# A change to a kernel

A Trainium2 kernel in raw Bass. Each change is traced through the code before it is run; then its result is given, and at the end why.

## The inputs

From the reference program:

~~~python
D_MODEL = 1024
BATCH = 1
SEQ = 128
DEPTH = 2
DEC_BATCH = 1
DEC_SEQ = 512
PAST_LEN = 128
GRID_W = 64
MIX_W = D_MODEL
HALF_W = MIX_W // 2
CONV_CH = HALF_W
CONV_K = 31
DIFF_HEADS = 4
DIFF_DH = HALF_W // (2 * DIFF_HEADS)
QK_W = DIFF_HEADS * 2 * DIFF_DH
AX_DIM = DIFF_DH // 2
ROPE_BASE = 10000.0
POOL_WINDOWS = (2, 4, 8, 16)
POOL_CH = HALF_W
POOL_GC = POOL_CH // len(POOL_WINDOWS)
SCONV_CH = HALF_W
SCONV_K = 3
N_GROUPS = 4
EXPERTS_PER_GROUP = 8
N_EXPERTS = N_GROUPS * EXPERTS_PER_GROUP
TOP_K = 2
EXPERT_HIDDEN = D_MODEL // 2
MOE_BLOCK = 128
Q_BLOCK = 128
N_EVEN = (DEPTH + 1) // 2
N_ODD = DEPTH // 2
N_ATTN_LAYERS = N_EVEN
EVEN_IN = 2 * CONV_CH + 3 * QK_W
ODD_IN = POOL_CH + 3 * SCONV_CH
EPS = 1e-6
kernel_name = 'hybrid_prefix_diffusion_step'
~~~

The reference program's inputs, by name, type and shape:

~~~text
x_prompt: float32 [1, 128, 1024]
x_sample: float32 [1, 512, 1024]
cache_k: float32 [1, 1, 128, 4, 2, 64]
cache_v: float32 [1, 1, 128, 4, 128]
c: float32 [1, 1024]
c_ctx: float32 [1024]
w_ada: float32 [2, 1024, 6144]
b_ada: float32 [2, 6144]
g_norm1: float32 [2, 1024]
g_norm2: float32 [2, 1024]
g_final: float32 [1024]
w_in_e: float32 [1, 1024, 2560]
conv_a_w: float32 [1, 31, 512]
conv_a_b: float32 [1, 512]
ln_a_g: float32 [1, 512]
ln_a_b: float32 [1, 512]
lam_q1: float32 [1, 64]
lam_k1: float32 [1, 64]
lam_q2: float32 [1, 64]
lam_k2: float32 [1, 64]
subln_g: float32 [1, 128]
w_out_e: float32 [1, 1024, 1024]
w_in_o: float32 [1, 1024, 2048]
pool_w: float32 [1, 4, 128, 128]
pool_scale: float32 [1, 512]
conv_d_w: float32 [1, 3, 512]
w_out_o: float32 [1, 1024, 1024]
w_router_g: float32 [2, 1024, 4]
b_router_g: float32 [2, 4]
w_router_e: float32 [2, 4, 1024, 8]
b_router_e: float32 [2, 4, 8]
w_gate: float32 [2, 32, 1024, 512]
w_up: float32 [2, 32, 1024, 512]
w_down: float32 [2, 32, 512, 1024]
~~~

## The kernel

This version passes the check below. Parts that the changes do not touch are left out, as marked.

~~~python
import math
from contextlib import ExitStack
import numpy as np
import concourse.bass as bass
from concourse import mybir
D, TOK, NT, DC = 1024, 640, 5, 8
NS, NP = 512, 128
HALF, HC = 512, 4
HEADS, DH, PAST = 4, 64, 128
TAPS, GRID_W, AX = 31, 64, 32
NG, EPG = 4, 8
NE = NG * EPG
HID = 512
CAP = 80
OVER = (2 * TOK) // (CAP + 1)
NBLK = NE + OVER
MORE = -(-TOK // CAP) - 1
NOROW = 65536.0
EPS = 1e-6
LAM_INIT = 0.8 - 0.6 * math.exp(-0.3 * 0)
SLOT = 4096
WINDOWS = (2, 4, 8, 16)
def shape_constants():
    inv = (np.float32(10000.0) ** (-np.arange(0, AX, 2, dtype=np.float32) / np.float32(AX))).astype(np.float32)
    pos = np.arange(NS)
    ar = (pos // GRID_W).astype(np.float32)[:, None] * inv[None]
    ac = (pos % GRID_W).astype(np.float32)[:, None] * inv[None]
    ang = np.concatenate([ar, ar, ac, ac], axis=1).T
    ang = np.concatenate([ang, ang], axis=0).astype(np.float32)
    rot = np.zeros((128, 128), np.float32)
    for m in range(128):
        if m % 32 < 16:
            rot[m + 16, m] = -1.0
        else:
            rot[m - 16, m] = 1.0
    strict = np.triu(np.ones((128, 128), np.float32), 1)
    square = np.concatenate([np.eye(128, dtype=np.float32), np.ones((128, 128), np.float32), strict, rot,
                             np.cos(ang), np.sin(ang)], axis=1)
    counts = np.zeros((HC, TOK), np.float32)
    for g, w in enumerate(WINDOWS):
        for start, n in ((0, NS), (NS, NP)):
            p = np.arange(n)
            counts[g, start:start + n] = 1.0 / (np.minimum(p + w // 2 - 1, n - 1) - np.maximum(p - w // 2, 0) + 1)
    iotas = np.concatenate([np.arange(NG) - 100, np.arange(EPG) - 100, np.arange(NE), np.arange(CAP),
                            np.arange(NBLK), np.arange(OVER)]).astype(np.float32)
    rows = np.zeros((128, 2, 2, NT), np.float32)
    tok = np.arange(NT)[None] * 128 + np.arange(128)[:, None]
    for k in range(2):
        rows[:, 0, k] = tok - NOROW
        rows[:, 1, k] = 2 * tok + k - NOROW
    return {"const_square": square, "const_counts": counts.reshape(-1), "const_iotas": iotas,
            "const_rows": rows.reshape(128, -1)}
def build(nc, a, out):
    f32, i32 = mybir.dt.float32, mybir.dt.int32
    ALU, ACT, AX_X = mybir.AluOpType, mybir.ActivationFunctionType, mybir.AxisListType.X
    SP, PE, DVE, POOL, ACTE = (mybir.EngineType.SP, mybir.EngineType.PE, mybir.EngineType.DVE,
                               mybir.EngineType.Pool, mybir.EngineType.Activation)
    ctx = ExitStack()
    with ctx:
        def sb(name, cols, dt=f32):
            return ctx.enter_context(nc.sbuf_tensor(name, [128, cols], dt))
        X = sb("x_residual", NT * D)[:, :].rearrange("p (t d) -> p t d", t=NT)
        BC = sb("gates_by_token", 4 * D)[:, :].rearrange("p (q c d) -> p q c d", q=2, c=2)
        RING = sb("weight_ring", 6 * SLOT)
        SQ = sb("square_consts", 4 * 128 + 2 * NS)
        ident, ones, strict, rot = (SQ[:, i * 128:(i + 1) * 128] for i in range(4))
        cos, sin = SQ[:, 512:512 + NS], SQ[:, 512 + NS:512 + 2 * NS]
        NIO = NG + EPG + NE + CAP + NBLK + OVER
        IO = sb("iotas", NIO)
        o = 0
        iota = {}
        for n, w in (("g", NG), ("e", EPG), ("E", NE), ("c", CAP), ("b", NBLK), ("o", OVER)):
            iota[n] = IO[:, o:o + w]
            o += w
        ROWS = sb("row_numbers", 20)[:, :].rearrange("p (s k t) -> p s k t", s=2, k=2)
# ... lines 76 to 86 left out
        MOD = sb("modulation_T", 2 * 96)[:, :].rearrange("p (l c s) -> p l c s", l=2, c=48)
        SC1 = sb("scale1_T", 32)[:, :].rearrange("p (l k s) -> p l k s", l=2, k=8)
        SC2 = sb("scale2_T", 32)[:, :].rearrange("p (l k s) -> p l k s", l=2, k=8)
        WR = sb("router_weights", 2 * DC * 36)[:, :].rearrange("p (l k n) -> p l k n", l=2, k=DC)
        BR = sb("router_bias", 72)[:, :].rearrange("p (l n) -> p l n", l=2)
# ... lines 92 to 99 left out
        IDX = sb("row_index_table", 2 * NBLK, i32)
        NBK = sb("further_blocks", 1 + OVER, i32)
        GI = [sb(f"gather_rows_{i}", 1, i32) for i in range(2)]
        SI = [sb(f"scatter_rows_{i}", 1, i32) for i in range(2)]
        SCR_N = 16128
        SCR = sb("scratch", SCR_N)
        def scr(at, n):
            assert at + n <= SCR_N
            return SCR[:, at:at + n]
        def slot(s):
            return RING[:, s * SLOT:(s + 1) * SLOT]
        free45 = RING[:, 4 * SLOT:6 * SLOT]
        hT = scr(0, DC * TOK).rearrange("p (k t) -> p k t", k=DC)
        XN = free45[:, 0:NT * D].rearrange("p (t d) -> p t d", t=NT)
# ... lines 114 to 116 left out
        V = scr(10240, NT * HALF).rearrange("p (t n) -> p t n", t=NT)
        KC = scr(12800, HALF)
        kcT = scr(13312, HALF).rearrange("p (h t) -> p h t", h=HC)
        VC = scr(13824, HALF)
        GA = scr(14336, TOK)
        SG = scr(14976, TOK)
        AT = scr(14336, 2 * TOK).rearrange("p (u t) -> p u t", u=2)
        RQ = scr(15616, NS)
        LAMV = scr(15616, 4 * DH)
        UPW, UOW = 15 * 3 + TOK, 15 + TOK
        UP = free45[:, 0:HC * UPW].rearrange("p (j w) -> p j w", j=HC)
        UO = free45[:, HC * UPW:HC * (UPW + UOW)].rearrange("p (j w) -> p j w", j=HC)
        assert HC * (UPW + UOW) + HC * TOK <= 2 * SLOT
        catU = free45[:, HC * (UPW + UOW):HC * (UPW + UOW) + HC * TOK].rearrange("p (j t) -> p j t", j=HC)
        QC = catU[:, 0, 0:NS]
        MU, RS = free45[:, 0:UOW], free45[:, UOW:2 * UOW]
        SQB = [free45[:, (2 + i) * UOW:(3 + i) * UOW] for i in range(2)]
        PR = scr(0, 4 * TOK).rearrange("p (u c t) -> p u c t", u=2, c=2)
        OR = scr(2560, NT * HALF).rearrange("p (t n) -> p t n", t=NT)
        oT = scr(5120, HC * TOK).rearrange("p (h t) -> p h t", h=HC)
        XPW = 8 * 3 + TOK
        TPW = 3 + TOK
        CNT = scr(5120, HC * TOK).rearrange("p (j t) -> p j t", j=HC)
        XP = scr(7680, XPW)
        PS2 = [scr(8400 + 700 * i, XPW) for i in range(2)]
        HD = scr(9800, TOK)
        CG = scr(10440, TOK)
        TP = scr(11080, TPW)
        CA = scr(11730, TPW)
        BG = scr(12380, TOK)
        DP = scr(13024, HC * TOK).rearrange("p (j t) -> p j t", j=HC)
        PW = scr(15584, HC * 128).rearrange("p (j e) -> p j e", j=HC)
        CAT = free45[:, 0:DC * TOK].rearrange("p (k t) -> p k t", k=DC)
        TMP = [scr(14336, 512)]
# ... lines 151 to 153 left out
        XG = [scr(8192 + D * i, D) for i in range(2)]
        XGT = [scr(10240 + DC * CAP * i, DC * CAP) for i in range(2)]
        HIDT = [scr(11520 + HC * CAP * i, HC * CAP) for i in range(2)]
        SIL = scr(12160, HC * CAP)
        YR = [scr(12480 + D * i, D) for i in range(2)]
        POSH = scr(10240, 10 * CAP).rearrange("p (a c) -> p a c", a=10)
        VAL = scr(10240 + 10 * CAP, 10 * 2 * NBLK).rearrange("p (a s b) -> p a s b", a=10, s=2)
        RT = 14528
        BOTH_AT = RT + 25
        YB = [scr(2 * D * i, 2 * D) for i in range(2)]
        GF = scr(4096, D)
        PB = [ctx.enter_context(nc.psum_tensor(f"psum_pair_{n}", [128, 1024], f32)) for n in "ABCD"]
        A_, B_, C_, D_ = range(4)
        HALVES = PB[B_][:, :].rearrange("p (h c) -> p h c", h=2)
        h2_dram = nc.dram_tensor("h2_rows", [TOK, D], f32, kind="Internal").ap()
        y_dram = nc.dram_tensor("expert_rows", [2 * TOK, D], f32, kind="Internal").ap()
        sems = {}
        def sig(name, *at):
            key = "_".join([name, *map(str, at)])
            if key not in sems:
                sems[key] = ctx.enter_context(nc.semaphore(key))
            return sems[key]
# ... lines 176 to 179 left out
        def ada_pages(l, lo, hi):
            w = a["w_ada"][l].rearrange("(k p) n -> p k n", p=128)
            return [(("ada", l, c), w[:, :, c * 512:(c + 1) * 512]) for c in range(lo, hi)]
        def in_pages(tag, w, n):
            w = w.rearrange("(k p) n -> p k n", p=128)
            return [((tag, c), w[:, :, c * 512:(c + 1) * 512]) for c in range(n)]
# ... lines 186 to 199 left out
        def page(eng, name):
            s, n = page_at[name]
            eng.wait_ge(slot_full[s], 16 * n)
            return slot(s).rearrange("p (k n) -> p k n", k=DC)
        def free_page(ins, name):
            ins.then_inc(slot_free[page_at[name][0]], 1)
        uses, count = {}, [0] * 4
        def put(pair, *name):
            uses[name] = (pair, count[pair])
            count[pair] += 1
        def put_ab(names):
            for i, n in enumerate(names):
                put(i % 2, *n)
        UNITS = [(t, h) for t in range(4) for h in range(HEADS)] + [(4, h) for h in range(HEADS)]
# ... lines 214 to 228 left out
        def put_tail(l):
            put_ab([("bc", l, q, c) for q in range(4) for c in range(2)])
            for i in range(2 * NT):
                put((C_, D_)[i % 2], "out", l, i)
            put_ab([("h2T", l, t) for t in range(NT)])
            put(C_, "logit", l)
            put(D_, "rank", l), put(D_, "table", l)
# ... lines 236 to 241 left out
        def fill(eng, *name):
            p, n = uses[name]
            if n:
                eng.wait_ge(psum_taken[p], n)
            return PB[p]
        def filled(ins, *name):
            ins.then_inc(psum_ready[uses[name][0]], 1)
        def take(eng, *name):
            p, n = uses[name]
            eng.wait_ge(psum_ready[p], n + 1)
            return PB[p]
        def took(ins, *name):
            ins.then_inc(psum_taken[uses[name][0]], 1)
        def after(eng, *name):
            p, n = uses[name]
            eng.wait_ge(psum_taken[p], n + 1)
        def chain(eng, name):
            s, n = sig(name), [0]
            def link(ins):
                ins.then_inc(s, 1)
                n[0] += 1
                eng.wait_ge(s, n[0])
            return link
        def cond_of(t):
            return 0 if t < 4 else 1
        block = ctx.enter_context(nc.Block())
        @block.sync
        def _(sp):
# ... lines 270 to 272 left out
            for l in range(2):
# ... lines 274 to 283 left out
                def gate_page(w, e):
                    return w[bass.ds(e, 1)].rearrange("a (p k) n -> p (a k n)", k=DC)
                def down_page(e):
                    return wd[bass.ds(e, 1)].rearrange("a (j p) n -> (a p) j n", p=128)
# ... lines 288 to 302 left out
                expert(1, 1, True)
                with nc.Fori(1, NE // 2, engines=(SP,)) as it:
                    for par in range(2):
                        expert(2 * it + par, par, False)
                sp.wait_ge(sig("routed", l), 1)
                nb = sp.value_load(NBK[0:1, 0:1], min_val=0, max_val=OVER)
                with nc.Fori(0, OVER, engines=(SP,)) as i:
                    with sp.If(nb > i):
                        e = sp.value_load(NBK[0:1, bass.ds(i + 1, 1)], min_val=0, max_val=NE - 1)
# ... lines 312 to 315 left out
                        sp.wait_ge(sig("more_down", l), i + 1)
                        sp.sem_inc(sig("more_slots_back", l), 1)
        @block.gpsimd
        def _(pool):
            link = chain(pool, "pool_step")
            for k in (6, 7):
                after(pool, "hT", 0, k)
            for j in range(HC):
                for at in (0, 15 + NS, 30 + TOK):
                    ins = pool.memset(UP[:, j, at:at + 15], 0.0)
            link(ins)
            for j in range(HC):
                after(pool, "ga", j)
                after(pool, "gb", j)
                pool.tensor_tensor(UP[:, j, 15:15 + NS], GA[:, 0:NS], SG[:, 0:NS], ALU.mult)
                pool.tensor_tensor(UP[:, j, 30 + NS:30 + TOK], GA[:, NS:], SG[:, NS:], ALU.mult).then_inc(sig("u_ready"), 1)
            n = 0
            for name, dst in (("q", qT), ("k", kT)):
                for j in range(HC):
                    n += 1
                    after(pool, "rot", name, j)
                    pool.tensor_tensor(QC, dst[:, j, 0:NS], cos, ALU.mult)
                    link(pool.tensor_tensor(RQ, RQ, sin, ALU.mult))
                    pool.tensor_tensor(dst[:, j, 0:NS], QC, RQ, ALU.add).then_inc(sig("roped"), 1)
            for l in range(2):
                if l == 1:
                    pool.wait_ge(sig("combined", 0), 1)
                    for at in (0, 8 + NS, 16 + TOK):
                        pool.memset(XP[:, at:at + 8], 0.0)
                    for at in (0, 1 + NS, 2 + TOK):
                        ins = pool.memset(TP[:, at:at + 1], 0.0)
                    ins.then_inc(sig("pads_zero"), 1)
                pool.wait_ge(sig("mixer_out_done", l), 1)
                pool.wait_ge(sig("x_mixed", l), 2 * NT)
                pool.memset(XG[0], 0.0)
                link(pool.memset(XG[1], 0.0))
                pool.wait_ge(sig("routed", l), 1)
                pool.wait_ge(sig("h2_stored", l, 0), 16 * ((NT + 1) // 2))
                pool.wait_ge(sig("h2_stored", l, 1), 16 * (NT // 2))
                gathered = [sig("gathered", l, i) for i in range(2)]
                scattered = [sig("scattered", l, i) for i in range(2)]
                copied = sig("rows_copied", l)
                def gather(b, par, turns, steps):
                    pool.tensor_copy(GI[par][0:CAP, :], IDX[0:CAP, bass.ds(b, 1)]).then_inc(copied, 1)
                    pool.wait_ge(copied, steps)
                    if turns is not None:
                        pool.wait_ge(sig("x_turned", l), turns)
                    pool.sem_inc(sig("gather_issued", l), 1)
                    pool.indirect_dma_start(XG[par][0:CAP, :], None, h2_dram, bass.IndirectOffsetOnAxis(GI[par][0:CAP, :], 0),
                                            bounds_check=TOK - 1, oob_is_err=False).then_inc(gathered[par], 16)
                def scatter(b, par, before, steps):
                    if before is not None:
                        pool.wait_ge(scattered[par], before)
                    pool.sem_inc(sig("scatter_issued", l), 1)
                    pool.tensor_copy(SI[par][0:CAP, :], IDX[0:CAP, bass.ds(b + NBLK, 1)]).then_inc(copied, 1)
                    pool.wait_ge(copied, steps)
                    pool.wait_ge(sig("y_left", l), b + 1)
                    pool.wait_ge(sig("y_right", l), b + 1)
                    pool.sem_inc(sig("scatter_issued", l), 1)
                    pool.indirect_dma_start(y_dram, bass.IndirectOffsetOnAxis(SI[par][0:CAP, :], 0), YR[par][0:CAP, :], None,
                                            bounds_check=2 * TOK - 1, oob_is_err=False).then_inc(scattered[par], 16)
                gather(0, 0, None, 1)
                gather(1, 1, None, 2)
                scatter(0, 0, None, 3)
                gather(2, 0, 1, 4)
                scatter(1, 1, None, 5)
                with nc.Fori(1, NE // 2 - 1, engines=(POOL,)) as it:
                    for par in range(2):
                        b = 2 * it + par
                        gather(b + 1, 1 - par, b, 4 * it + 2 * par + 2)
                        scatter(b, par, 16 * it, 4 * it + 2 * par + 3)
                gather(NE - 1, 1, NE - 2, 2 * NE - 2)
                scatter(NE - 2, 0, 8 * NE - 16, 2 * NE - 1)
                scatter(NE - 1, 1, 8 * NE - 16, 2 * NE)
                for i in range(2):
                    pool.wait_ge(scattered[i], 8 * NE)
                nb = pool.value_load(NBK[0:1, 0:1], min_val=0, max_val=OVER)
                with nc.Fori(0, OVER, engines=(POOL,)) as i:
                    with pool.If(nb > i):
                        pool.tensor_copy(GI[0][0:CAP, :], IDX[0:CAP, bass.ds(i + NE, 1)])
                        pool.tensor_copy(SI[0][0:CAP, :], IDX[0:CAP, bass.ds(i + NE + NBLK, 1)]).then_inc(sig("more_copied", l), 1)
                        pool.wait_ge(sig("more_copied", l), i + 1)
                        pool.sem_inc(sig("gather_issued", l), 1)
                        pool.indirect_dma_start(XG[0][0:CAP, :], None, h2_dram, bass.IndirectOffsetOnAxis(GI[0][0:CAP, :], 0),
                                                bounds_check=TOK - 1, oob_is_err=False).then_inc(sig("more_gathered", l), 16)
                        pool.wait_ge(sig("more_left", l), i + 1)
                        pool.wait_ge(sig("more_right", l), i + 1)
                        pool.sem_inc(sig("scatter_issued", l), 1)
                        pool.indirect_dma_start(y_dram, bass.IndirectOffsetOnAxis(SI[0][0:CAP, :], 0), YR[0][0:CAP, :], None,
                                                bounds_check=2 * TOK - 1, oob_is_err=False).then_inc(sig("more_scattered", l), 16)
                        pool.wait_ge(sig("more_scattered", l), 16 * i + 16)
                        pool.sem_inc(sig("more_done", l), 1)
                pool.sem_inc(sig("experts_done", l), 1)
        @block.scalar
        def _(act):
            link = chain(act, "act_step")
            rows4, rows1, rows2, rows3 = (scr(14336 + 128 * i, 128) for i in range(4))
            act.dma_start(rows4[0:8, :], a["c"][0].rearrange("(k p) -> k p", p=128)).then_inc(sig("cond_loaded"), 16)
            act.dma_start(rows4[8:16, :], a["c_ctx"].rearrange("(k p) -> k p", p=128)).then_inc(sig("cond_loaded"), 16)
            act.dma_start(SQ[:, :], a["const_square"]).then_inc(sig("consts_loaded"), 16)
            n = 0
            for dst, parts in ((rows1, [a["b_ada"].rearrange("l (c p) -> (l c) p", p=128), a["g_norm1"].rearrange("l (c p) -> (l c) p", p=128),
                                        a["conv_a_b"].rearrange("l (c p) -> (l c) p", p=128), a["ln_a_g"].rearrange("l (c p) -> (l c) p", p=128),
                                        a["ln_a_b"].rearrange("l (c p) -> (l c) p", p=128), a["pool_scale"].rearrange("l (c p) -> (l c) p", p=128)]),
                               (rows2, [a["conv_a_w"][0].rearrange("t (c p) -> (t c) p", p=128), a["subln_g"]]),
                               (rows3, [a["conv_d_w"][0].rearrange("t (c p) -> (t c) p", p=128), a["g_norm2"].rearrange("l (c p) -> (l c) p", p=128)])):
                at = 0
                for src in parts:
                    m = src.shape[0]
                    act.dma_start(dst[at:at + m, :], src).then_inc(sig("params_loaded"), 16)
                    at += m
                    n += 1
            for i, nm in enumerate(("lam_q1", "lam_k1", "lam_q2", "lam_k2")):
                act.dma_start(LAMV[:, i * DH:(i + 1) * DH], a[nm][0].partition_broadcast(128)).then_inc(sig("lam_loaded"), 16)
# ... lines 430 to 444 left out
            def squares(gate, junk):
                for t in range(NT):
                    gate(t)
                    act.activation(junk, X[:, t, :], ACT.Square, accum_out=ssq[:, t:t + 1]).then_inc(sig("squares_done"), 1)
                    act.wait_ge(sig("squares_done"), NT * NORM[0] + t + 1)
                NORM[0] += 1
                act.wait_ge(sig("mean_square"), NORM[0])
                act.activation(rstd, rstd, ACT.Sqrt).then_inc(sig("root_done"), 1)
            NORM = [0]
            def first_norm(l):
                def gate(t):
                    if l == 0:
                        act.wait_ge(sig("x_loaded"), 32)
                    else:
                        act.wait_ge(sig("combined", 0), t + 1)
# ... lines 460 to 484 left out
            def experts(l):
                xt, gu, hid, yd = (sig(n, l) for n in ("x_turned", "gate_up_done", "hidden", "down_done"))
                def turn(b1, par):
                    act.wait_ge(xt, b1)
                    act.activation(XGT[par].rearrange("p (b c) -> p b c", b=2), PB[A_][:, :].rearrange("p (b c) -> p b c", b=2)[:, :, 0:4 * CAP],
                                   ACT.Copy).then_inc(sig("x_ready", l), 1)
                def body(b, par, first, last, before):
                    for h in range(2):
                        act.wait_ge(gu, 2 * b + h + 1)
                        act.activation(SIL[:, 2 * CAP * h:2 * CAP * (h + 1)], PB[B_][:, 512 * h:512 * h + 2 * CAP],
                                       ACT.Silu).then_inc(sig("silu", l), 1)
                    if not last:
                        turn(b + 2, 1 - par)
                    act.wait_ge(yd, 2 * b + 1)
                    if before is not None:
                        act.wait_ge(sig("scattered", l, par), before)
                    act.activation(YR[par][0:CAP, 0:512], PB[C_][0:CAP, 0:512], ACT.Copy).then_inc(sig("y_left", l), 1)
                turn(1, 0)
                body(0, 0, True, False, None)
                body(1, 1, False, False, None)
                with nc.Fori(1, NE // 2 - 1, engines=(ACTE,)) as it:
                    for par in range(2):
                        body(2 * it + par, par, False, False, 16 * it)
                body(NE - 2, 0, False, False, 8 * NE - 16)
                body(NE - 1, 1, False, True, 8 * NE - 16)
                for i in range(2):
                    act.wait_ge(sig("scattered", l, i), 8 * NE)
                nb = act.value_load(NBK[0:1, 0:1], min_val=0, max_val=OVER)
                with nc.Fori(0, OVER, engines=(ACTE,)) as i:
                    with act.If(nb > i):
                        act.wait_ge(sig("more_turned", l), i + 1)
# ... lines 516 to 573 left out
            def exps(u):
                w = NS + PAST if UNITS[u][0] < 4 else NP
                for c in range(2):
                    take(act, "s", u, c)
                    act.wait_ge(sig("max_ready"), 2 * u + c + 1)
                    if u >= 2 and c == 0:
                        take(act, "aT", u - 2)
                    took(act.activation(PR[:, u % 2, c, 0:w], PB[uses[("s", u, c)][0]][:, 0:w], ACT.Exp, bias=snb[:, u % 2, c:c + 1],
                                        scale=DH ** -0.5, accum_out=sl[:, u % 2, c:c + 1]), "s", u, c)
            def turned(u):
                w = NS + PAST if UNITS[u][0] < 4 else NP
                p = take(act, "aT", u)
                if u >= 2:
                    take(act, "av", u - 2)
                took(act.activation(AT[:, u % 2, 0:w], p[:, 0:w], ACT.Copy), "aT", u)
            NU = len(UNITS)
# ... lines 590 to 638 left out
        def _(dve):
# ... lines 640 to 653 left out
                took(dve.tensor_copy(dst[:, :], p[:, 0:w]), "par", i + 1)
# ... lines 655 to 657 left out
            def modulation(l, part):
                p = take(dve, "ada", l, part)
                lo, hi = (0, 16) if part == 0 else (16, 48)
                took(tt(MOD[:, l, lo:hi, :], p[:, 2 * lo:2 * hi].rearrange("p (c s) -> p c s", s=2),
                        b_adaT[:, l, lo:hi].unsqueeze(2).broadcast_to([128, hi - lo, 2]), ALU.add), "ada", l, part)
                after(dve, "ada", l, part)
                if part == 0:
                    ins = stt(SC1[:, l], MOD[:, l, 8:16, :], 1.0, g_n1T[:, l, :].unsqueeze(2).broadcast_to([128, DC, 2]), ALU.add, ALU.mult)
                    ins.then_inc(sig("modulated", l), 1)
                else:
                    ins = stt(SC2[:, l], MOD[:, l, 32:40, :], 1.0, g_n2T[:, l, :].unsqueeze(2).broadcast_to([128, DC, 2]), ALU.add, ALU.mult)
                    ins.then_inc(sig("modulated2", l), 1)
            NORM = [0]
            def inverse_root():
                NORM[0] += 1
                dve.wait_ge(sig("squares_done"), NT * NORM[0])
                ts(rstd, ssq, 1.0 / D, EPS, ALU.mult, ALU.add).then_inc(sig("mean_square"), 1)
                dve.wait_ge(sig("root_done"), NORM[0])
                link(dve.reciprocal(rstd, rstd))
            def first_norm(l):
                inverse_root()
                for t in range(NT):
                    ts(XN[:, t, :], X[:, t, :], rstd[:, t:t + 1], None, ALU.mult).then_inc(sig("normed", l), 1)
                for k in range(1, DC, 2):
                    if k == 1:
                        dve.wait_ge(sig("modulated", l), 1)
                    p = take(dve, "hT", l, k)
                    ts(hT[:, k, 0:NS], p[:, 0:NS], SC1[:, l, k, 0:1], MOD[:, l, k, 0:1], ALU.mult, ALU.add)
                    took(ts(hT[:, k, NS:], p[:, NS:TOK], SC1[:, l, k, 1:2], MOD[:, l, k, 1:2], ALU.mult, ALU.add), "hT", l, k)
            def residual(l):
                for i in range(2 * NT):
                    n, t = divmod(i, NT)
                    if i == 0:
                        for c in range(2):
                            after(dve, "bc", l, 0, c)
                    p = take(dve, "out", l, i)
                    cols = slice(n * 512, (n + 1) * 512)
                    took(tt(TMP[0], p[:, 0:512], BC[:, 0, cond_of(t), cols], ALU.mult), "out", l, i)
                    after(dve, "out", l, i)
                    tt(X[:, t, cols], X[:, t, cols], TMP[0], ALU.add).then_inc(sig("x_mixed", l), 1)
                    dve.wait_ge(sig("x_mixed", l), i + 1)
            def second_norm(l):
                inverse_root()
                for q in (2, 3):
                    for c in range(2):
                        after(dve, "bc", l, q, c)
                for t in range(NT):
                    if t >= 2:
                        take(dve, "h2T", l, t - 2)
                        dve.wait_ge(sig("h2_stored", l, t % 2), 16 * (t // 2))
                    link(stt(H2[t % 2], X[:, t, :], rstd[:, t:t + 1], M2[:, 0, cond_of(t)], ALU.mult, ALU.mult))
                    tt(H2[t % 2], H2[t % 2], M2[:, 1, cond_of(t)], ALU.add).then_inc(sig("h2_ready", l), 1)
            def routing(l):
                at = [BOTH_AT + NT * NE]
                dve.wait_ge(sig("tables_loaded"), 16 * 16)
                def tmp(*shape):
                    n = int(np.prod(shape))
                    v = scr(at[0], n)
                    at[0] += n
                    if len(shape) == 2:
                        v = v.rearrange("p (a b) -> p a b", a=shape[0])
                    if len(shape) == 3:
                        v = v.rearrange("p (a b c) -> p a b c", a=shape[0], b=shape[1])
                    return v
                LG = tmp(NT, 36)
# ... lines 723 to 736 left out
                link(tt(oh, oh, iog, ALU.mult))
                link(dve.tensor_reduce(gi, oh, AX_X, ALU.min))
                link(tt(oh, iog, top(gi, NG), ALU.is_equal))
                prod, e8 = tmp(NT * NG, EPG), tmp(NT, EPG)
# ... lines 741 to 745 left out
                for k in range(2):
                    link(dve.tensor_reduce(vm[:, k], e8, AX_X, ALU.max))
                    link(tt(ohe[:, k], e8, top(vm[:, k], EPG), ALU.is_equal))
                    link(tt(ohe[:, k], ohe[:, k], ioe, ALU.mult))
                    link(dve.tensor_reduce(vi, ohe[:, k], AX_X, ALU.min))
                    link(tt(ohe[:, k], ioe, top(vi, EPG), ALU.is_equal))
                    if k == 0:
                        link(stt(e8, ohe[:, 0], -3e38, e8, ALU.mult, ALU.add))
                e2 = scr(RT + 20, 5)
                tt(e2, vm[:, 1], vm[:, 0], ALU.subtract).then_inc(sig("router_z", l), 1)
                ch = tmp(2, NT * NE)
                ch5 = ch.rearrange("p k (t g e) -> p k t g e", t=NT, g=NG)
                for k in range(2):
                    for t in range(NT):
                        ins = tt(ch5[:, k, t], oh[:, t, :].unsqueeze(2).broadcast_to([128, NG, EPG]),
                                 ohe[:, k, t, :].unsqueeze(1).broadcast_to([128, NG, EPG]), ALU.mult)
                link(ins)
                both = scr(BOTH_AT, NT * NE)
                tt(both, ch[:, 0], ch[:, 1], ALU.add).then_inc(sig("chosen", l), 1)
                dve.wait_ge(sig("router_exp", l), 1)
                gs = tmp(NT)
                link(dve.tensor_reduce(gs, z, AX_X, ALU.add))
                dve.wait_ge(sig("router_exp", l), 2)
                d2 = tmp(NT)
                link(ts(d2, e2, 1.0, None, ALU.add))
                link(tt(gs, gs, d2, ALU.mult))
                link(dve.reciprocal(WT1, gs))
                link(tt(WT2, WT1, e2, ALU.mult))
                p = take(dve, "rank", l)
                rk = tmp(192)
                took(dve.tensor_copy(rk, p[:, 0:192]), "rank", l)
                after(dve, "rank", l)
                ranks, cnt = rk[:, 0:160], rk[:, 160:192]
                nov, ovs, ovt = tmp(NE), tmp(NE), tmp(NE)
                link(ts(nov, cnt, float(CAP), None, ALU.is_gt))
                for j in range(2, MORE + 1):
                    link(stt(nov, cnt, float(CAP * j), nov, ALU.is_gt, ALU.add))
                src, dst = nov, ovs
                for s in (1, 2, 4, 8, 16):
                    tt(dst[:, s:], src[:, s:], src[:, :NE - s], ALU.add)
                    link(dve.tensor_copy(dst[:, 0:s], src[:, 0:s]))
                    src, dst = dst, (ovt if dst is ovs else ovs)
                ove = src
                start = dst
                link(tt(start, ove, nov, ALU.subtract))
                cmp = prod.rearrange("p a b -> p (a b)")
                ebk = tmp(OVER)
                for half in ((0, 5), (5, 10), (10, OVER)):
                    m = half[1] - half[0]
                    c3 = cmp[:, 0:m * NE].rearrange("p (a b) -> p a b", a=m)
                    link(tt(c3, ove.unsqueeze(1).broadcast_to([128, m, NE]),
                            iota["o"][:, half[0]:half[1]].unsqueeze(2).broadcast_to([128, m, NE]), ALU.is_le))
                    link(dve.tensor_reduce(ebk[:, half[0]:half[1]], c3, AX_X, ALU.add))
                link(ts(ebk, ebk, float(NE - 1), None, ALU.min))
                dve.tensor_copy(NBK[:, 0:1], ove[:, NE - 1:NE])
                link(dve.tensor_copy(NBK[:, 1:], ebk))
                res = tmp(3, 2 * NT)
                for w in range(3):
                    for k in range(2):
                        c3 = cmp[:, 0:NT * NE].rearrange("p (t e) -> p t e", t=NT)
                        m1 = ch[:, k].rearrange("p (t e) -> p t e", t=NT)
                        m2 = (ranks.rearrange("p (t e) -> p t e", t=NT), iota["E"].unsqueeze(1).broadcast_to([128, NT, NE]),
                              start.unsqueeze(1).broadcast_to([128, NT, NE]))[w]
                        link(tt(c3, m1, m2, ALU.mult))
                        link(dve.tensor_reduce(res[:, w, k * NT:(k + 1) * NT], c3, AX_X, ALU.add))
                rank, exp_, st_ = res[:, 0], res[:, 1], res[:, 2]
                q, gt = tmp(10), tmp(10)
                link(ts(q, rank, float(CAP), None, ALU.is_ge))
                link(ts(gt, q, 1.0, None, ALU.mult))
                for j in range(2, MORE + 1):
                    link(stt(q, rank, float(CAP * j), q, ALU.is_ge, ALU.add))
                link(stt(rank, q, -float(CAP), rank, ALU.mult, ALU.add))
                link(tt(st_, st_, q, ALU.add))
                link(ts(st_, st_, float(NE - 1), None, ALU.add))
                link(tt(st_, st_, exp_, ALU.subtract))
                link(tt(st_, st_, gt, ALU.mult))
                link(tt(exp_, exp_, st_, ALU.add))
                for i in range(10):
                    k, t = divmod(i, NT)
                    ts(POSH[:, i, :], iota["c"], rank[:, i:i + 1], None, ALU.is_equal)
                    for s in range(2):
                        ins = ts(VAL[:, i, s, :], iota["b"], exp_[:, i:i + 1], ROWS[:, s, k, t:t + 1], ALU.is_equal, ALU.mult)
                ins.then_inc(sig("one_hots", l), 1)
                p = take(dve, "table", l)
                took(ts(IDX[0:CAP, :], p[0:CAP, 0:2 * NBLK], NOROW, None, ALU.add), "table", l)
                after(dve, "table", l)
                dve.memset(small[:, 157:158], 0.0).then_inc(sig("routed", l), 1)
            def experts(l):
                def body(b, par, before):
                    for h in range(2):
                        dve.wait_ge(sig("silu", l), 2 * b + h + 1)
                        cols = slice(2 * CAP * h, 2 * CAP * (h + 1))
                        tt(HIDT[par][:, cols], PB[B_][:, 512 * h + 2 * CAP:512 * h + 4 * CAP], SIL[:, cols], ALU.mult).then_inc(sig("hidden", l), 1)
                    dve.wait_ge(sig("down_done", l), 2 * b + 2)
                    if before is not None:
                        dve.wait_ge(sig("scattered", l, par), before)
                    dve.tensor_copy(YR[par][0:CAP, 512:1024], PB[C_][0:CAP, 512:1024]).then_inc(sig("y_right", l), 1)
                body(0, 0, None)
                body(1, 1, None)
                with nc.Fori(1, NE // 2, engines=(DVE,)) as it:
                    for par in range(2):
                        body(2 * it + par, par, 16 * it)
                for i in range(2):
                    dve.wait_ge(sig("scattered", l, i), 8 * NE)
                nb = dve.value_load(NBK[0:1, 0:1], min_val=0, max_val=OVER)
                with nc.Fori(0, OVER, engines=(DVE,)) as i:
                    with dve.If(nb > i):
                        dve.wait_ge(sig("more_silu", l), i + 1)
# ... lines 854 to 892 left out
            def maxima(u):
                w = NS + PAST if UNITS[u][0] < 4 else NP
                for c in range(2):
                    p = take(dve, "s", u, c)
                    link(dve.tensor_reduce(smx[:, u % 2, c:c + 1], p[:, 0:w], AX_X, ALU.max))
                    ts(snb[:, u % 2, c:c + 1], smx[:, u % 2, c:c + 1], -DH ** -0.5, None, ALU.mult).then_inc(sig("max_ready"), 1)
            def mixed(u):
                w = NS + PAST if UNITS[u][0] < 4 else NP
                for c in range(2):
                    after(dve, "s", u, c)
                link(dve.reciprocal(sr[:, u % 2, :], sl[:, u % 2, :]))
                link(tt(sr[:, u % 2, 1:2], sr[:, u % 2, 1:2], lam_neg, ALU.mult))
                link(ts(PR[:, u % 2, 1, 0:w], PR[:, u % 2, 1, 0:w], sr[:, u % 2, 1:2], None, ALU.mult))
                stt(PR[:, u % 2, 0, 0:w], PR[:, u % 2, 0, 0:w], sr[:, u % 2, 0:1], PR[:, u % 2, 1, 0:w], ALU.mult, ALU.add).then_inc(sig("a_ready"), 1)
            def heads_out(u):
                t, h = UNITS[u]
                p = take(dve, "av", u)
                took(dve.tensor_copy(OR[:, t, h * 128:(h + 1) * 128], p[:, 0:128]), "av", u)
            NU = len(UNITS)
# ... lines 912 to 935 left out
            for j in range(HC):
# ... lines 937 to 950 left out
                for s in range(j + 1):
# ... lines 952 to 954 left out
                    src = dst
                half = WINDOWS[j] // 2
                tt(DP[:, j, 0:NS], src[:, 8 - half:8 - half + NS], CNT[:, j, 0:NS], ALU.mult)
                link(tt(DP[:, j, NS:], src[:, 16 + NS - half:16 + TOK - half], CNT[:, j, NS:], ALU.mult))
                tt(DP[:, j, 0:NS], DP[:, j, 0:NS], XP[:, 8:8 + NS], ALU.subtract)
                tt(DP[:, j, NS:], DP[:, j, NS:], XP[:, 16 + NS:16 + TOK], ALU.subtract).then_inc(sig("pooled"), 1)
# ... lines 961 to 969 left out
        def _(pe):
# ... lines 971 to 980 left out
            def modulation(l, part):
                p = fill(pe, "ada", l, part)
                if l == 0 and part == 0:
                    after(pe, "cond")
                pages = range(4) if part == 0 else range(4, 12)
                for c in pages:
                    w = page(pe, ("ada", l, c))
                    for m in range(4):
                        ch = 4 * c + m
                        for k in range(DC):
                            ins = mm(p[:, 2 * ch:2 * ch + 2], w[:, k, m * 128:(m + 1) * 128], condT[:, k:16:8], start=(k == 0), stop=(k == DC - 1))
                    free_page(ins, ("ada", l, c))
            def first_norm(l):
                pe.wait_ge(sig("normed", l), NT)
                for k in range(DC):
                    p = fill(pe, "hT", l, k)
                    for t in range(NT):
                        ins = pe.transpose(p[:, t * 128:(t + 1) * 128], XN[:, t, k * 128:(k + 1) * 128], ident)
                    filled(ins, "hT", l, k)
                for k in (DC - 2, DC - 1):
                    after(pe, "hT", l, k)
            def project(w, j, *name):
                p = fill(pe, *name)
                for cols in (slice(0, NS), slice(NS, TOK)):
                    for k in range(DC):
                        ins = mm(p[:, cols], w[:, k, j * 128:(j + 1) * 128], hT[:, k, cols], start=(k == 0), stop=(k == DC - 1))
                filled(ins, *name)
                return ins
            def spread(l):
                pe.wait_ge(sig("modulated2", l), 1)
                for q, src in enumerate((MOD[:, l, 16:24, :], MOD[:, l, 40:48, :], SC2[:, l], MOD[:, l, 24:32, :])):
                    for c in range(2):
                        p = fill(pe, "bc", l, q, c)
                        for k in range(DC):
                            ins = mm(p[:, k * 128:(k + 1) * 128], src[:, k, c:c + 1].broadcast_to([128, 128]), ident, start=True, stop=True)
                        filled(ins, "bc", l, q, c)
            def out_projection(l, tag, cat):
                for i in range(2 * NT):
                    n, t = divmod(i, NT)
                    w = page(pe, (tag, n))
                    p = fill(pe, "out", l, i)
                    for k in range(DC):
                        ins = mm(p[:, 0:512], cat(k)[:, t * 128:(t + 1) * 128], w[:, k, :], start=(k == 0), stop=(k == DC - 1))
                    filled(ins, "out", l, i)
                pe.drain().then_inc(sig("mixer_out_done", l), 1)
                for n in range(2):
                    pe.sem_inc(slot_free[page_at[(tag, n)][0]], 1)
            def router(l):
                if l == 0:
# ... lines 1030 to 1057 left out
            def experts(l):
                fulls = moe_base[l][0]
                def turn_rows(par, ins_sem):
                    for k in range(DC):
                        at = (k // 4) * 512 + (k % 4) * CAP
                        ins = pe.transpose(PB[A_][:, at:at + CAP], XG[par][0:CAP, k:D:DC], ident[0:CAP, 0:CAP])
                    ins.then_inc(ins_sem, 1)
                def gate_up(s0, par, half):
                    wg, wu = (slot(s0 + i).rearrange("p (k n) -> p k n", k=DC) for i in range(2))
                    for j in (2 * half, 2 * half + 1):
                        for i, w in enumerate((wg, wu)):
                            at = 512 * half + (2 * i + j % 2) * CAP
                            for k in range(DC):
                                ins = mm(PB[B_][:, at:at + CAP], w[:, k, j * 128:(j + 1) * 128],
                                         XGT[par][:, k * CAP:(k + 1) * CAP], start=(k == 0), stop=(k == DC - 1))
                    return ins
                def down(s0, par, n, gate=None):
                    wd = slot(s0 + 2).rearrange("p (j n) -> p j n", j=HC)
                    for j in range(HC):
                        if j == 2 and gate is not None:
                            gate()
                        ins = mm(PB[C_][0:CAP, n * 512:(n + 1) * 512], HIDT[par][:, j * CAP:(j + 1) * CAP], wd[:, j, n * 512:(n + 1) * 512],
                                 start=(j == 0), stop=(j == HC - 1))
                    return ins
                def body(b, par, fill_no, first, last, gath):
# ... lines 1083 to 1085 left out
                    pe.wait_ge(sig("x_ready", l), b + 1)
                    if not first:
                        pe.wait_ge(sig("hidden", l), 2 * b)
                    for half in range(2):
                        gate_up(s0, par, half).then_inc(sig("gate_up_done", l), 1)
                    if not last:
                        pe.wait_ge(sig("gathered", l, 1 - par), gath)
                        turn_rows(1 - par, sig("x_turned", l))
                    pe.wait_ge(slot_full[s0 + 2], fill_no(s0 + 2))
                    pe.wait_ge(sig("hidden", l), 2 * b + 1)
                    if not first:
                        pe.wait_ge(sig("y_left", l), b)
                        pe.wait_ge(sig("y_right", l), b)
                    down(s0, par, 0, lambda: pe.wait_ge(sig("hidden", l), 2 * b + 2)).then_inc(sig("down_done", l), 1)
                    down(s0, par, 1).then_inc(sig("down_done", l), 1)
                pe.wait_ge(sig("gathered", l, 0), 16)
                turn_rows(0, sig("x_turned", l))
                body(0, 0, lambda s: 16 * (fulls[s] + 1), True, False, 16)
                body(1, 1, lambda s: 16 * (fulls[s] + 1), False, False, 32)
                with nc.Fori(1, NE // 2 - 1, engines=(PE,)) as it:
                    for par in range(2):
                        body(2 * it + par, par, lambda s: 16 * it + 16 * (fulls[s] + 1), False, False, 16 * it + 16 + 16 * par)
                body(NE - 2, 0, lambda s: 16 * (fulls[s] + NE // 2), False, False, 8 * NE)
                body(NE - 1, 1, lambda s: 16 * (fulls[s] + NE // 2), False, True, None)
                pe.wait_ge(sig("y_left", l), NE)
                pe.wait_ge(sig("y_right", l), NE)
                nb = pe.value_load(NBK[0:1, 0:1], min_val=0, max_val=OVER)
                with nc.Fori(0, OVER, engines=(PE,)) as i:
                    with pe.If(nb > i):
                        pe.wait_ge(sig("more_gathered", l), 16 * i + 16)
# ... lines 1116 to 1123 left out
            def ready_now(*name):
                pe.drain().then_inc(psum_ready[uses[name][0]], 1)
# ... lines 1126 to 1132 left out
            pe.drain().then_inc(slot_free[page_at[("in_e", 0)][0]], 1)
            pe.sem_inc(slot_free[page_at[("in_e", 1)][0]], 1)
            for c, name in ((2, "q"), (3, "k")):
                w = page(pe, ("in_e", c))
# ... lines 1137 to 1177 left out
            def scores(u):
                t, h = UNITS[u]
                for c in range(2):
                    p = fill(pe, "s", u, c)
                    rows = slice(c * DH, (c + 1) * DH)
                    q = qT[rows, h, t * 128:(t + 1) * 128]
                    if t < 4:
                        mm(p[:, 0:NS], q, kT[rows, h, 0:NS], start=True, stop=True)
                        filled(mm(p[:, NS:NS + PAST], q, kcT[rows, h, :], start=True, stop=True), "s", u, c)
                    else:
                        filled(mm(p[:, 0:NP], q, kT[rows, h, NS:], start=True, stop=True), "s", u, c)
            def turn(u):
                p = fill(pe, "aT", u)
                pe.wait_ge(sig("a_ready"), u + 1)
                for i in range(5 if UNITS[u][0] < 4 else 1):
                    ins = pe.transpose(p[:, i * 128:(i + 1) * 128], PR[:, u % 2, 0, i * 128:(i + 1) * 128], ident)
                filled(ins, "aT", u)
            def values(u):
                t, h = UNITS[u]
                p = fill(pe, "av", u)
                after(pe, "aT", u)
                hc = slice(h * 128, (h + 1) * 128)
                vs = [V[:, i, hc] for i in range(4)] + [VC[:, hc]] if t < 4 else [V[:, 4, hc]]
                for i, v in enumerate(vs):
                    ins = mm(p[:, 0:128], AT[:, u % 2, i * 128:(i + 1) * 128], v, start=(i == 0), stop=(i == len(vs) - 1))
                filled(ins, "av", u)
            pe.wait_ge(sig("roped"), 8)
            NU = len(UNITS)
# ... lines 1206 to 1231 left out
            for c in range(1, 4):
                pe.sem_inc(slot_free[page_at[("in_o", c)][0]], 1)
            pe.wait_ge(sig("counts_loaded"), 32)
            for j in range(HC):
# ... lines 1236 to 1247 left out
_INS = ["x_prompt", "x_sample", "cache_k", "cache_v", "c", "c_ctx", "w_ada", "b_ada", "g_norm1", "g_norm2", "g_final",
# ... lines 1249 to 1251 left out
_OUTS = [("y_prompt", (1, 128, 1024)), ("y_sample", (1, 512, 1024)), ("new_cache_k", (1, 1, 128, 4, 2, 64)),
         ("new_cache_v", (1, 1, 128, 4, 128))]
def kernel(**inputs):
# ... lines 1255 to 1258 left out
    for name, value in [(n, inputs[n]) for n in _INS] + list(shape_constants().items()):
        value = np.ascontiguousarray(value)
        arrays[name] = value
        aps[name] = nc.dram_tensor(name, value.shape, mybir.dt.from_np(value.dtype), kind="ExternalInput").ap()
    outs = {n: nc.dram_tensor(n, s, mybir.dt.float32, kind="ExternalOutput").ap() for n, s in _OUTS}
# ... lines 1264 to 1267 left out
~~~

## The check

Each version is built for the chip and then run in the instruction-level simulator with its race detector on. The run must end, and the outputs must be finite and agree with the reference within bounds. A version can fail by a data race, a semaphore race, a deadlock, NaN or inf, wrong values, a read of memory that it has not written, or a refusal by the build. The simulator fills memory that was never written with NaN and refuses most reads of bytes that still belong to an earlier tile. The race detector takes semaphore waits and drains, with what follows from them, as order. Queue order serves between TensorE's matmuls and transposes, except in the row-tile case below; on another engine it does not order a compute instruction's write after an earlier compute instruction's read, whatever the distance. It also counts as data races, when nothing orders them, two engines on one PSUM bank and 32-partition quadrant, reads included; two matmuls from different row tiles of one tiling mode into one bank and quadrant; and two Pool instructions in which different Q7 cores both read or both write the same 16 partitions, the cores being counted from each operand's start partition. A wait on an engine's compute instruction covers its earlier compute instructions. Most reads of SBUF or PSUM bytes last written under another tensor's name are refused, padding included.

## Change 1, to the kernel above

~~~diff
--- before.py
+++ after.py
@@ -11,7 +11,7 @@
 NG, EPG = 4, 8
 NE = NG * EPG
 HID = 512
-CAP = 80
+CAP = 96
 OVER = (2 * TOK) // (CAP + 1)
 NBLK = NE + OVER
 MORE = -(-TOK // CAP) - 1
@@ -356,10 +356,11 @@
                 scattered = [sig("scattered", l, i) for i in range(2)]
                 copied = sig("rows_copied", l)
                 def gather(b, par, turns, steps):
+                    if turns is not None:
+                        pool.wait_ge(sig("x_turned", l), turns)
+                        pool.sem_inc(sig("gather_issued", l), 1)
                     pool.tensor_copy(GI[par][0:CAP, :], IDX[0:CAP, bass.ds(b, 1)]).then_inc(copied, 1)
                     pool.wait_ge(copied, steps)
-                    if turns is not None:
-                        pool.wait_ge(sig("x_turned", l), turns)
                     pool.sem_inc(sig("gather_issued", l), 1)
                     pool.indirect_dma_start(XG[par][0:CAP, :], None, h2_dram, bass.IndirectOffsetOnAxis(GI[par][0:CAP, :], 0),
                                             bounds_check=TOK - 1, oob_is_err=False).then_inc(gathered[par], 16)
@@ -376,15 +377,15 @@
                                             bounds_check=2 * TOK - 1, oob_is_err=False).then_inc(scattered[par], 16)
                 gather(0, 0, None, 1)
                 gather(1, 1, None, 2)
-                scatter(0, 0, None, 3)
-                gather(2, 0, 1, 4)
-                scatter(1, 1, None, 5)
+                gather(2, 0, 1, 3)
+                scatter(0, 0, None, 4)
+                gather(3, 1, 2, 5)
+                scatter(1, 1, None, 6)
                 with nc.Fori(1, NE // 2 - 1, engines=(POOL,)) as it:
                     for par in range(2):
                         b = 2 * it + par
-                        gather(b + 1, 1 - par, b, 4 * it + 2 * par + 2)
-                        scatter(b, par, 16 * it, 4 * it + 2 * par + 3)
-                gather(NE - 1, 1, NE - 2, 2 * NE - 2)
+                        gather(b + 2, par, b + 1, 4 * it + 2 * par + 3)
+                        scatter(b, par, 16 * it, 4 * it + 2 * par + 4)
                 scatter(NE - 2, 0, 8 * NE - 16, 2 * NE - 1)
                 scatter(NE - 1, 1, 8 * NE - 16, 2 * NE)
                 for i in range(2):
@@ -790,7 +791,7 @@
                 link(tt(start, ove, nov, ALU.subtract))
                 cmp = prod.rearrange("p a b -> p (a b)")
                 ebk = tmp(OVER)
-                for half in ((0, 5), (5, 10), (10, OVER)):
+                for half in [(b0, min(b0 + NT, OVER)) for b0 in range(0, OVER, NT)]:
                     m = half[1] - half[0]
                     c3 = cmp[:, 0:m * NE].rearrange("p (a b) -> p a b", a=m)
                     link(tt(c3, ove.unsqueeze(1).broadcast_to([128, m, NE]),
~~~

### Trace

1. Hunks in order.
   - Hunk 1: `CAP` goes from 80 to 96. It moves OVER (15 to 13), NBLK (47 to 45), MORE (7 to 6), and every shape built from CAP, among them XGT, HIDT, SIL, POSH, VAL, row counts of XG/YR/GI/SI/IDX, and PSUM columns in pairs A, B and C.
   - Hunk 2: in `gather`, the `x_turned` wait moves ahead of the copy into GI, with one more `sem_inc` of `gather_issued`.
   - Hunk 3: the Pool order becomes gathers two blocks ahead, with new `rows_copied` counts and `x_turned` counts; `gather(NE - 1, ...)` after the loop goes.
   - Hunk 4: the overflow chunks are computed in steps of NT; this touches `cmp`, `ebk` and `iota["o"]`.

2. Hunk 1, routing sizes. OVER = 1280 // 97 = 13 and NBLK = 32 + 13 = 45. MORE = ceil(640/96) - 1 = 6, enough for ranks up to 639, since 6*96 = 576 and 7*96 = 672. POSH spans 10240 to 11200, and VAL spans 11200 to 11200 + 900 = 12100. These stay below RT = 14528 and were 1740 columns in total before, 1860 now. The IDX columns are 90 and `IDX[0:CAP, bass.ds(b + NBLK, 1)]` follows NBLK. No overlap arises here among the printed names.

3. Hunk 1, PSUM. `turn_rows` places chunk k at `(k // 4) * 512 + (k % 4) * CAP`, so the last chunk in a bank ends at 3*96 + 96 = 384 of 512. `gate_up` places at `512 * half + (2 * i + j % 2) * CAP`, also ending at 384. `down` writes 96 partitions by 512 columns, one bank. DVE reads 192 to 384 of each B half, matching `2 * CAP` to `4 * CAP`. Each output stays in its 2 KiB bank, which is the limit the Trainium skill gives on its PSUM page. Closed.

4. Hunk 1, SBUF scratch. The offsets of the expert buffers are partly literal:
   - `XGT = [scr(10240 + DC * CAP * i, DC * CAP) ...]`: each 768 wide, so XGT[0] = 10240..11008 and XGT[1] = 11008..11776.
   - `HIDT = [scr(11520 + HC * CAP * i, HC * CAP) ...]`: each 384 wide, so HIDT[0] = 11520..11904 and HIDT[1] = 11904..12288.
   - `SIL = scr(12160, HC * CAP)`: 12160..12544.
   - `YR = [scr(12480 + D * i, D) ...]`: YR[0] = 12480..13504.

   At CAP 80 the ends were 11520, 12160 and 12480, exactly the next starts. At 96, XGT[1] shares 11520..11776 with HIDT[0], HIDT[1] shares 12160..12288 with SIL, and SIL shares 12480..12544 with YR[0]. The assert in `scr` only tests `at + n <= SCR_N`, so it refuses none of this.

5. Is the XGT[1]/HIDT[0] overlap ordered by something? Block 0 is run by hand.
   - PE: `gate_up(...)` raises `gate_up_done` to 1 and 2, then waits `gathered[1]` for 32 or its given count and does `turn_rows(1, ...)`, raising `x_turned` to 2. The printed call is `body(0, 0, ..., True, False, 16)`, so that count is 16.
   - ACT: for h = 0 and 1 it waits `gate_up_done`, writes SIL and raises `silu`. Then `turn(b + 2, 1 - par)` is `turn(2, 1)`: it waits `x_turned >= 2` and writes XGT[1], columns 11008..11776.
   - DVE: it waits `silu >= 1` and writes `HIDT[0][:, 0:192]` at 11520..11712, then waits `silu >= 2` and writes 11712..11904.

   ACT in `turn(2, 1)` waits only on PE's `x_turned`. PE waits for `hidden` only after `turn_rows`, at `pe.wait_ge(sig("hidden", l), 2 * b + 1)`. The three omitted lines at the head of PE's `body` come before the first `gate_up`, so cannot wait on this block's hidden values, which depend on it. So nothing orders the ACT write of XGT[1] with the DVE writes of HIDT[0].

6. The partner reads share the fault. PE `down` reads `HIDT[par][:, j * CAP:(j + 1) * CAP]` after `hidden`; j = 0 and 1 read 11520..11712 and j = 2 reads 11712..11808. Before those matmuls PE does not wait for `x_ready` 2, so ACT's XGT[1] write also races PE's read. Whichever write lands last, either the hidden values of block 0 or chunks 5 to 7 of block 1's XGT are damaged. This stands on every schedule as an unordered pair, in the first block of layer 0.

7. Hunk 2: does moving the wait expose GI or XG? Rewriting GI[par] needs the earlier gather on that parity to have read it. `x_turned >= b + 1` follows PE's wait on `gathered[par]`, the full completion count, so both XG[par] and GI[par] are free. The first two gathers pass None and have fresh buffers. The additional `gather_issued` increment has no printed waiter.

8. Hunk 3, counts. Copies run g0 1, g1 2, g2 3, s0 4, g3 5, s1 6. In the loop at it = 1, par 0: g4 waits 4 + 0 + 3 = 7 and s2 waits 8; par 1 gives 9 and 10. At it = 7, par 0 (b = 14): 31 and 32. At it = 14, par 1 (b = 29): gather(31) 61 and scatter 62. The tail scatters wait 63 and 64. All match. The removed gather of block 31 is the loop's last.

9. Hunk 3, deadlock? gather(3, 1, 2, 5) needs `x_turned` 2, raised in PE body 0 before block 1 is computed; scatter(0) ahead of it needs only block 0's `y_left` and `y_right`. gather(4) needs `x_turned` 3, raised in PE body(1) after `gathered[0] >= 32`, the already issued gather 2. No cycle appears. Could a later gather on one parity meet PE's earlier wait? It is issued only after `x_turned` shows that wait has passed.

10. Hunk 4: `prod` is `tmp(NT * NG, EPG)`, 160 columns, and the chunks (0,5), (5,10), (10,13) need at most 5*32 = 160. Closed.

11. Weighing: the reordered gather pipeline and the chunks hold. The literal offsets 11520, 12160 and 12480 do not move with CAP, and the first consequence is ACT's XGT[1] write against DVE's HIDT[0] write and PE's HIDT[0] read in block 0. Wrong values would also follow, but the unordered accesses are certain and met first. The forecast is a data race.

Verdict before the run: it fails with a data race (chance of passing: 3 in 100).

### Result

The version failed with a data race.

~~~text
RaceCondition: Single-core race (core 0)
WRITE(scratch) without proper synchronization with prior op READ(scratch) which is PE instruction #1735, but this WRITE is only synchronized with PE instructions through #1734.
Prior Instruction I-5382 :  PE Matmult wait:S[hidden_0]>=1 out=[dt.float32@psum_pair_C_set:[[1024, 96], [1, 512]]] in=[dt.float32@weight_ring_set+8192:[[24576, 128], [1, 512]], dt.float32@scratch_set+11520:[[16128, 128], [1, 96]]] start_tensor_calc=True stop_tensor_calc=False tile_size=(128, 128) tile_position=(0, 0) 
Current Instruction I-1277 : ACT Activation wait:S[x_turned_0]>=2 out=[dt.float32@scratch_set+11008:[[16128, 128], [1, 768]]] in=[dt.float32@psum_pair_A_set:[[1024, 128], [512, 2], [1, 384]], 0, 1, 0] func=ActivationFunctionType.Copy  update:S[x_ready_0]++1
~~~

## Trying a fix

Step 6, from step 4's offsets, found it: PE #1735 reads 96 columns of HIDT[0] from 11520 after `hidden_0>=1`, while ACT, waiting only for `x_turned_0>=2`, writes XGT[1], 768 columns from 11008. `CAP = 96` sets it off; SIL and YR[0] need separating too.

~~~diff
--- before.py
+++ after.py
@@ -154,6 +154,7 @@
         XG = [scr(8192 + D * i, D) for i in range(2)]
         XGT = [scr(10240 + DC * CAP * i, DC * CAP) for i in range(2)]
-        HIDT = [scr(11520 + HC * CAP * i, HC * CAP) for i in range(2)]
-        SIL = scr(12160, HC * CAP)
+        HIDT = [BC[:, 0, i, 0:HC * CAP] for i in range(2)]
+        assert HC * CAP <= D and 10240 + (2 * DC + HC) * CAP <= 12480
+        SIL = scr(10240 + 2 * DC * CAP, HC * CAP)
         YR = [scr(12480 + D * i, D) for i in range(2)]
         POSH = scr(10240, 10 * CAP).rearrange("p (a c) -> p a c", a=10)
~~~

XGT ends at 11776, SIL at 12160, before YR at 12480, and RT stays at 14528. Packing everything in scratch would reach 14976. HIDT takes the mixer gates in `BC[:, 0]`, last read by `residual`; the next `spread` follows the experts on PE. The risk is a left-out use of that half of BC, or of the changed SIL columns by the layer 1 mixer. Both look unlikely, so a pass is expected. Chance of passing: 85 in 100.

The patched version passed the check.

The run confirms that the moved buffers race with nothing in the simulator; the patched version was not run on a chip. The patch cures the fault, keeps `CAP = 96` and adds no wait. That `BC[:, 0]` is free during the experts was partly a guess at left-out lines. The patch ties `HIDT` to the gates' storage, and the literals 10240 and 12480 remain, now guarded by the new assert. No hunk was tested alone.

## Why change 1 failed

Where one engine writes bytes that another reads or writes, waits, or what follows from them, must order the two accesses, and the wait for the transpose does not cover the later matmul. At `CAP` 80 disjoint columns, not a wait, protected these lines.

A chip could be harmed: the Trainium skill's overview says engines run independently and unsynchronised access to the same memory is a real hazard. ACT can overwrite hidden values before PE reads them.

The trace in hindsight. Steps 4 to 6 decided it, and step 6 named the reported pair.

False words:
- Step 1: "PSUM columns in pairs A, B and C". In C the line `PB[C_][0:CAP, n * 512:(n + 1) * 512]` makes `CAP` the partition count; its columns stay at 512, as step 3 says.
- Step 2: "No overlap arises here among the printed names". `VAL` at 11200..12100 shares columns with `XGT[1]` (11008..11776) and `HIDT`; `routed`, raised after the table is taken, separates these uses.
- Step 5: "for 32 or its given count". The count is 16, as its next sentence says.
- Step 6: "Whichever write lands last", something is damaged. If ACT's write lands after PE's last read of `HIDT[0]` in block 0, no value still needed is lost. The race is certain; the wrong values of step 11 are only possible.
- Step 7: "have fresh buffers". In layer 1 `GI` was used by layer 0; Pool's `y_left` and `y_right` waits ahead of the last scatters, and the `more_left` and `more_right` waits in each further block, had closed that.

Step 5 also leans on left-out lines at the head of PE's `body`; the result supports its reading. The further overlaps named in step 4, `HIDT[1]` with `SIL` and `SIL` with `YR[0]`, are gone from the patched version. Its passing run keeps `CAP` at 96, so it also clears, in the simulator, the sizes of steps 2 and 3, the reordered gathers of steps 7 to 9 and the chunks of step 10.

To carry over. When a size constant grows, recompute the end of every buffer sized by it against the next literal offset in the same scratch tensor; a bounds assert on the whole tensor does not catch neighbours that overlap.
